# Transformer block: delta rule, differential attention and a sixteen-expert mixture layer

A Trainium2 kernel in Tile, and a series of changes to it. Each change is traced through the code, then its result is given.

The kernel runs one block over 512 tokens: normalisation, projections, a delta-rule scan, differential attention, gating, and a layer of 16 experts of which each token takes two. Weight blocks follow one list, `stream`: `load_to` brings each into a tag `B` tile of `bp` (19 slots), and `split_to` cuts it into two halves, each kept as a high and a low part that `mm3` multiplies in three terms. For each expert, `gather` collects up to 128 rows of `h1d` through an indirect DMA, `up` and `down` run on the tensor engine, and the weighted result is added into `acc` by an indirect DMA; the last expert is added through the matrix `to_row` instead. Experts with more than 128 tokens are completed in a dynamic loop under `tc.If(top > 128)`. Tile orders all of this from the tiles' reads and writes and from the release of slots; `strict` and `behind` add program-order edges in the code.

## The inputs

The reference program's inputs, by name, type and shape:

~~~text
x: float32 [1, 512, 1024]
p: float32 [1, 1, 512, 256]
emb_ln_g: float32 [1024]
emb_ln_b: float32 [1024]
w_in: float32 [1, 1024, 5640]
b_in: float32 [1, 5640]
conv_w: float32 [1, 4, 1536]
dn_a_log: float32 [1, 4]
dn_dt_bias: float32 [1, 4]
dn_norm_w: float32 [1, 128]
w_dn_o: float32 [1, 512, 1024]
da_lq1: float32 [1, 64]
da_lk1: float32 [1, 64]
da_lq2: float32 [1, 64]
da_lk2: float32 [1, 64]
da_subln_w: float32 [1, 128]
w_da_o: float32 [1, 512, 1024]
w_out: float32 [1, 1024, 1024]
ln1_g: float32 [1, 1024]
ln1_b: float32 [1, 1024]
w_router_group: float32 [1, 1024, 4]
b_router_group: float32 [1, 4]
w_router_expert: float32 [1, 1024, 16]
b_router_expert: float32 [1, 16]
w_exp_gate: float32 [1, 16, 1024, 256]
w_exp_up: float32 [1, 16, 1024, 256]
w_exp_down: float32 [1, 16, 256, 1024]
w_ple_gate: float32 [1, 1024, 1024]
b_ple_gate: float32 [1, 1024]
w_ple_proj: float32 [1, 256, 1024]
ln2_g: float32 [1, 1024]
ln2_b: float32 [1, 1024]
~~~

## The kernel

This version passes the check below. Parts that the changes do not touch are left out, as marked.

~~~python
import math
from contextlib import ExitStack, contextmanager
import concourse.bass as bass
import concourse.tile as tile
from concourse import mybir
from concourse._compat import with_exitstack
F32 = mybir.dt.float32
F32R = mybir.dt.float32r
BF16 = mybir.dt.bfloat16
I32 = mybir.dt.int32
AF = mybir.ActivationFunctionType
OP = mybir.AluOpType
AX = mybir.AxisListType
PSUM = bass.MemoryType.PSUM
DRAM = bass.MemoryType.DRAM
S = 512
D = 1024
NT = 4
NE = 16
ALPHA = 2.0 ** 0.25
LN_EPS = 1e-5
RMS_EPS = 1e-6
LAM_INIT = 0.8 - 0.6 * math.exp(-0.3 * 0)
BIG = 1e30
PGW = (262, 262, 262, 258)
PW = 504
C_EMBG, C_EMBB, C_BIN, C_CONV, C_DNW, C_SUB = 0, 8, 16, 56, 104, 105
NCOL = 106
R_ALOG, R_DT, R_LQ, R_LK = 0, 4, 8, 136
R_BB, R_BPG = 264, 784
R_EG, R_EB, R_G1, R_B1, R_G2, R_B2 = 1828, 2852, 3876, 4900, 5924, 6948
NROW = 7972
K_ID, K_U, K_ONE, K_CAP, K_M1, K_M2, K_IOTA, K_PID = 0, 128, 256, 384, 512, 576, 640, 768
K_DESC = 773
K_DIST = 780
NCST = 780 + 512
NKEEP = 780
NB, NM, NM2, NX, NY = 19, 13, 7, 3, 2
LOADS, SPLITS, PGL, AHEAD, PRE, LSLOPE, LMIN = 7, 2, 8, 3, 4, 0.5, 3
def steps(gen):
    for _ in gen:
        pass
def weave(main, side, per):
    n = 0
    live = True
    for _ in main:
        n += 1
        if live and n % per == 0:
            live = next(side, None) is not None
    for _ in side:
        pass
@with_exitstack
def block_kernel(ctx, tc, x, pT, wA, wB, wO, wM, wPG, wPP, wE, wD, cols, rows, consts, out):
    nc = tc.nc
    PE, DVE, ACT, POOL = nc.tensor, nc.vector, nc.scalar, nc.gpsimd
    cp = ctx.enter_context(tc.tile_pool(name="cp", bufs=1))
    bp = ctx.enter_context(tc.tile_pool(name="bp", bufs=NB))
    sp = ctx.enter_context(tc.tile_pool(name="sp", bufs=3))
    mps = ExitStack()
    mp = mps.enter_context(tc.tile_pool(name="mp", bufs=NM))
    pg = ctx.enter_context(tc.tile_pool(name="pg", bufs=3, space=PSUM))
    pt = ctx.enter_context(tc.tile_pool(name="pt", bufs=5, space=PSUM))
    dp = ctx.enter_context(tc.tile_pool(name="dp", bufs=1, space=DRAM))
    n_tiles = [0]
    mids = [mp]
    def nm(base):
        n_tiles[0] += 1
        return f"{base}_{n_tiles[0]}"
    def big(shape, dt=F32, name="big"):
        return bp.tile([128] + list(shape), dt, name=nm(name), tag="B")
    def mid(shape, dt=F32, name="mid"):
        return mids[-1].tile([128] + list(shape), dt, name=nm(name), tag="M")
    def small(w, dt=F32, name="small"):
        return cp.tile([128, w], dt, name=nm(name))
    def tiny(w, name, dt=F32):
        return sp.tile([128, w], dt, name=name, tag="tiny4")
    def bank(name="ps"):
        return pt.tile([128, 512], F32, name=nm(name), tag="T")
    def gbank(name="pg"):
        return pg.tile([128, 512], F32, name=nm(name), tag="G")
    def h4(ap):
        return ap.rearrange("p (h d) -> p h d", h=4)
    def bc(ap2, n):
        return ap2.rearrange("p (h o) -> p h o", o=1).to_broadcast([128, 4, n])
    def row_ap(off, n):
        return bass.AP(tensor=rows.tensor, offset=rows.offset + off, ap=[[0, 128], [1, n]])
    @contextmanager
    def strict(*engines):
        traced = nc.cur_bb.bb.instructions
        n0 = len(traced)
        yield
        for eng in engines:
            mine = [i for i in traced[n0:] if i.engine == eng.engine]
            for a_, b_ in zip(mine, mine[1:]):
                tc.add_manual_dep(b_, a_.name, mybir.DependencyInfo(mybir.DependencyClass.NoSync, mybir.DependencyReason.DATA),
                                  reason="program order")
    def behind(eng):
        return tc.issue_after(next(i for i in reversed(nc.cur_bb.bb.instructions) if i.engine == eng.engine))
    cst = cp.tile([128, NKEEP], F32, name="cst")
    emb = big([2, 1024], name="emb")
    xt = [big([2, 1024], name="x") for _ in range(2)]
    ptile = big([2, 512], name="ptile")
    def load_x(t):
        nc.sync.dma_start(xt[t // 2][:, t % 2, :], x[t * 128:(t + 1) * 128, :])
# ... lines 105 to 107 left out
    col = cp.tile([128, NCOL], F32, name="col")
# ... lines 109 to 116 left out
    half = cp.tile([128, 32], F32, name="half")
    POOL.memset(half[:, :16], -0.5)
    POOL.memset(half[:, 16:], 0.5)
    junk = cp.tile([128, 128], F32, name="junk")
    def pool_pow(out_ap, in_ap, n, neg=True):
        e = half[:, 0:n] if neg else half[:, 16:16 + n]
        POOL.tensor_tensor(out_ap, in_ap, e, op=OP.pow)
    stream = [("PP", 0, wPP, [2, 1024])]
    for c in range(2):
        stream.append(("B", c, wB[c], [8, 260]))
    for c in range(12):
        stream.append(("A", c, wA[c], [8, 256]))
    for a in range(2):
        for j in range(2):
            stream.append(("A", 12 + 4 * a + 2 * j, wA[12 + 4 * a + 2 * j], [8, 256]))
            stream.append(("A", 13 + 4 * a + 2 * j, wA[13 + 4 * a + 2 * j], [8, 256]))
            stream.append(("O", (a, j), wO[a, j], [4, 512]))
    for c in range(4):
        stream.append(("M", c, wM[c], [4, 512]))
    for c in range(3):
        stream.append(("PG", c, wPG[c], [8, 262]))
    for e in range(NE):
        stream.append(("E", (e, 0), wE[e, 0], [4, 512]))
        stream.append(("E", (e, 1), wE[e, 1], [4, 512]))
        if e:
            stream.append(("D", e - 1, wD[e - 1], [2, 1024]))
        if e == 4 - PRE:
            stream.append(("PG", 3, wPG[3], [8, 262]))
    stream.append(("D", NE - 1, wD[NE - 1], [2, 1024]))
    where = {(k, i): n for n, (k, i, _, _) in enumerate(stream)}
    raw, parts = {}, {}
    nload, nsplit = [0], [0]
    def flat(ap, nd):
        return ap if nd == 2 else ap.rearrange("p a b -> p (a b)")
    def load_to(n):
        while nload[0] < min(n, len(stream)):
            i = nload[0]
            k, _, src, shp = stream[i]
            raw[i] = big(shp, name="w" + k)
            nc.sync.dma_start(flat(raw[i], 3), flat(src, 3))
            nload[0] += 1
    def split_to(n):
        while nsplit[0] < min(n, 2 * len(stream)):
            i, j = divmod(nsplit[0], 2)
            k, _, _, shp = stream[i]
            load_to(i + 1)
            n2, w = shp[0] // 2, shp[1]
            r = raw[i][:, j * n2:(j + 1) * n2, :]
            hl = big([2, n2, w], F32R, name="s" + k)
            ACT.activation(hl[:, 0], r, AF.Copy)
            DVE.tensor_tensor(hl[:, 1], r, hl[:, 0].bitcast(F32), op=OP.subtract)
            parts[i, j] = hl
            if j:
                raw.pop(i)
            nsplit[0] += 1
    def weights(kind, idx, loads=3, splits=2):
        n = where[kind, idx]
        n2 = stream[n][3][0] // 2
        load_to(n + 1 + loads)
        def get(k, sl=slice(None)):
            j, kk = divmod(k, n2)
            split_to(2 * n + j + 1 + splits)
            hl = parts[n, j]
            return hl[:, 0, kk, sl], hl[:, 1, kk, sl]
        return get
    def mm3(ps, n, term):
        for i in range(n):
            (lh, ll), (rh, rl) = term(i)
            PE.matmul(ps, lh, rh, start=i == 0, stop=False)
            PE.matmul(ps, lh, rl, start=False, stop=False)
            PE.matmul(ps, ll, rh, start=False, stop=i == n - 1)
            yield 1
    load_to(1)
# ... lines 190 to 197 left out
    nc.sync.dma_start(rw, row_ap(0, R_LQ))
    bb = [mid([260], name="bb") for _ in range(2)]
    for i in range(2):
        nc.sync.dma_start(bb[i], row_ap(R_BB + 260 * i, 260))
    ppd = dp.tile([S, D], F32, name="ppd")
    pth = big([2, 512], F32R, name="pth")
    ptl = big([2, 512], F32R, name="ptl")
    def split_p():
        ACT.activation(pth, ptile, AF.Copy)
        DVE.tensor_tensor(ptl, ptile, pth.bitcast(F32), op=OP.subtract)
    def ple_proj():
        w = weights("PP", 0, loads=2, splits=0)
        po = [big([2, 1024], name="PPo") for _ in range(2)]
        for t in range(NT):
            tq = slice(t * 128, (t + 1) * 128)
            for nh in range(2):
                ps = gbank()
                sl = slice(nh * 512, (nh + 1) * 512)
                yield from mm3(ps, 2, lambda k: ((pth[:, k, tq], ptl[:, k, tq]), w(k, sl)))
                ACT.activation(po[t // 2][:, t % 2, sl], ps, AF.Copy, scale=0.5 / ALPHA)
            nc.sync.dma_start(ppd[tq, :], po[t // 2][:, t % 2, :])
    hTh = [big([4, 512], F32R, name="hTh") for _ in range(2)]
    hTl = [big([4, 512], F32R, name="hTl") for _ in range(2)]
    h0d = dp.tile([S, D], F32, name="h0d")
    def row_stats(src, r, eps):
        st = sp.tile([128, 2, 6], F32, name="bnst")
        mv = sp.tile([128, 2], F32, name="bnmv", tag="tiny4")
        for i in range(2):
            DVE.bn_stats(st[:, i, :], src[:, i * 512:(i + 1) * 512])
        DVE.bn_aggr(mv, st)
        ve = tiny(1, "bnve")
        DVE.tensor_scalar(ve, mv[:, 1:2], eps, None, op0=OP.add)
        pool_pow(r, ve, 1)
        return mv[:, 0:1]
    rstd0 = small(4, name="rstd0")
    def affine(ht, mu, r, gb):
        DVE.scalar_tensor_tensor(ht, ht, mu, gb[:, 0, :], op0=OP.subtract, op1=OP.mult)
        DVE.scalar_tensor_tensor(ht, ht, r, gb[:, 1, :], op0=OP.mult, op1=OP.add)
    def norm_rows(ht, r, gb, eps=LN_EPS):
        affine(ht, row_stats(ht, r, eps), r, gb)
    def turn_rows(ht, hh, hl, tq):
        for kk in range(2):
            ps = bank("psh")
            for k in range(4):
                PE.transpose(ps[:, k * 128:(k + 1) * 128], ht[:, (kk * 4 + k) * 128:(kk * 4 + k + 1) * 128], ident)
            ACT.activation(hh[kk][:, :, tq], h4(ps), AF.Copy)
            DVE.tensor_tensor(hl[kk][:, :, tq], h4(ps), hh[kk][:, :, tq].bitcast(F32), op=OP.subtract)
    def x_rows(t):
        return xt[t // 2][:, t % 2, :]
    def stats0(t):
        return row_stats(x_rows(t), rstd0[:, t:t + 1], LN_EPS)
    def keep0(t):
        nc.sync.dma_start(h0d[t * 128:(t + 1) * 128, :], x_rows(t))
    def turn0(t):
        turn_rows(x_rows(t), hTh, hTl, slice(t * 128, (t + 1) * 128))
    nmu0 = small(4, name="nmu0")
    ss0 = small(4, name="ss0")
    def sums0(t):
# ... lines 256 to 265 left out
        ACT.activation(x_rows(t), x_rows(t), AF.Identity, bias=nmu, scale=rs)
        POOL.tensor_tensor(x_rows(t), x_rows(t), emb[:, 0, :], op=OP.mult)
        yield 1
    def shifted0(t):
        DVE.tensor_tensor(x_rows(t), x_rows(t), emb[:, 1, :], op=OP.add)
    def hk(k):
        return hTh[k // 4][:, k % 4, :], hTl[k // 4][:, k % 4, :]
    def cut(pair, tq):
        return pair[0][:, tq], pair[1][:, tq]
    ple = ple_proj()
    def ple_steps(n):
        for _ in range(n):
            next(ple, None)
# ... lines 279 to 316 left out
    VB = big([4, 520], name="VB")
    def vda(c, t):
        w = weights("B", c)
        ps = gbank()
        tq = slice(t * 128, (t + 1) * 128)
        steps(mm3(ps[:, :260], 8, lambda k: (cut(hk(k), tq), w(k))))
        DVE.tensor_tensor(VB[:, t, c * 260:(c + 1) * 260], ps[:, :260], bb[c], op=OP.add)
    with strict(PE, DVE, ACT):
        vda(0, 0)
# ... lines 326 to 333 left out
    def proj(c, use):
        w = weights("A", c)
        for i in range(2):
            ps = gbank()
            yield from mm3(ps, 8, lambda k: (w(k, slice(i * 128, (i + 1) * 128)), hk(k)))
            use(2 * c + i, ps)
    def bcol(b):
        return col[:, C_BIN + b:C_BIN + b + 1]
    def conv_to(dst, b0):
        def use(b, ps):
            pad = mid([515], name="pad")
            POOL.memset(pad[:, 0:3], 0.0)
            w = [col[:, C_CONV + 4 * b + j:C_CONV + 4 * b + j + 1] for j in range(4)]
            ACT.activation(pad[:, 3:515], ps, AF.Identity, bias=bcol(b))
            acc = mid([512], name="acc")
            ACT.activation(acc, ps, AF.Identity, bias=bw3[:, b:b + 1], scale=w[3])
            for j in range(3):
                DVE.scalar_tensor_tensor(acc, pad[:, j:j + 512], w[j], acc, op0=OP.mult, op1=OP.add)
            th = mid([512], name="th")
            ACT.activation(th, acc, AF.Tanh, scale=0.5)
            DVE.scalar_tensor_tensor(dst[:, b - b0, :], th, 1.0, acc, op0=OP.add, op1=OP.mult)
        return use
    def projs(c0, use):
        yield from proj(c0, use)
        yield from proj(c0 + 1, use)
    KT = big([4, 512], name="KT")
    steps(projs(0, conv_to(KT, 0)))
    b2 = cp.tile([128, 4, 4], F32, name="b2")
    ACT.activation(b2, VB[:, :, 256:260], AF.Tanh, scale=0.5)
    DVE.tensor_scalar(b2, b2, 1.0, 0.5, op0=OP.add, op1=OP.mult)
    ax = cp.tile([128, 4, 4], F32, name="ax")
    DVE.tensor_tensor(ax, VB[:, :, 516:520],
                      rw[:, R_DT:R_DT + 4].rearrange("p (o h) -> p o h", o=1).to_broadcast([128, 4, 4]), op=OP.add)
    aa = cp.tile([128, 4, 4], F32, name="aa")
# ... lines 368 to 371 left out
    gg = cp.tile([128, 4, 4], F32, name="gg")
# ... lines 373 to 379 left out
    PT = big([4, 4, 128], name="PT")
    AT = big([4, 4, 128], name="AT")
    X = big([4, 4, 128], name="X")
    T = big([4, 4, 128], name="T")
    KG = big([3, 4, 128], name="KG")
    PX = big([2, 32, 32], name="PX")
    PB, XB = PX[:64, 0], PX[:64, 1]
    PBd = dp.tile([4, 4, 4, 32, 32], F32, name="PBd")
    XBd = dp.tile([4, 4, 4, 32, 32], F32, name="XBd")
    def hcol(a, c, h):
        return a[:, c * 4 + h:c * 4 + h + 1]
    def prep_k():
# ... lines 392 to 415 left out
        DVE.tensor_scalar(se, se, 0.25, None, op0=OP.mult)
        pool_pow(sv, se, 16, neg=False)
        yield 1
        for c in range(4):
# ... lines 420 to 424 left out
            E = AT[:, c]
# ... lines 426 to 433 left out
            P_ = PT[:, c]
# ... lines 435 to 440 left out
        nc.sync.dma_start(PB, PBd.rearrange("c b h j i -> (c b h) j i"))
        POOL.memset(XB, 0.0)
        POOL.memset(XB.rearrange("p a b -> p (a b)")[:, 0:1024:33], 1.0)
        POOL.memset(X, 0.0)
        TB = mid([256], name="TB")[:64]
        for i in range(31, 0, -1):
# ... lines 447 to 459 left out
    QT = big([4, 512], name="QT")
    VT = big([4, 512], name="VT")
    def qv():
        yield from projs(2, conv_to(QT, 4))
        yield from projs(4, conv_to(VT, 8))
    weave(qv(), prep_k(), 1)
    ZG = big([4, 512], name="ZG")
    OR = big([4, 4, 128], name="OR")
    def zgate(b, ps):
        zb = mid([512], name="zb")
        ACT.activation(zb, ps, AF.Identity, bias=bcol(b))
        th = mid([512], name="zth")
        ACT.activation(th, zb, AF.Tanh, scale=0.5)
        DVE.scalar_tensor_tensor(ZG[:, b - 12, :], th, 1.0, zb, op0=OP.add, op1=OP.mult)
    KA = big([4, 512], name="KA")
    QA = big([4, 512], name="QA")
    def to_qa(b, ps):
        ACT.activation(QA[:, b - 16, :], ps, AF.Identity, bias=nbq[:, b - 16:b - 15], scale=-0.125)
    def to_ka(b, ps):
        ACT.activation(KA[:, b - 20, :], ps, AF.Identity, bias=bcol(b))
    def zqk():
        yield from proj(7, zgate)
        yield from projs(8, to_qa)
        yield from projs(10, to_ka)
    def inverse():
# ... lines 485 to 501 left out
        def ev(a):
            return a.rearrange("p h (n t s) -> p h n t s", n=2, t=2)[:, :, :, 0, :]
        def od(a):
            return a.rearrange("p h (n t s) -> p h n t s", n=2, t=2)[:, :, :, 1, :]
        def q4(a):
            return a.rearrange("p (h n s) -> p h n s", h=4, n=2)
        mk = cst[:, K_M1:K_M1 + 64].rearrange("p (o n s) -> p o n s", o=1, n=2).to_broadcast([128, 4, 2, 32])
        Zs = []
        for c in range(4):
# ... lines 511 to 513 left out
            Z = mid([4, 128], name="Z")
# ... lines 515 to 528 left out
        for c in range(4):
# ... lines 530 to 532 left out
            Z = mid([4, 64], name="Z2")
# ... lines 534 to 542 left out
    def scan():
        ST = None
        for c in range(4):
# ... lines 546 to 548 left out
            for h in range(4):
                PE.transpose(psv[:, h * 128:(h + 1) * 128], VT[:, h, tk], ident)
            vs = mid([4, 128], name="vs")
            for h in range(4):
                ACT.activation(vs[:, h, :], psv[:, h * 128:(h + 1) * 128], AF.Copy, scale=hcol(sv, c, h))
# ... lines 554 to 563 left out
            for h in range(4):
                PE.matmul(py[:, h * 128:(h + 1) * 128], X[:, c, h, :], vs[:, h, :], start=True, stop=True)
            vt = mid([4, 128], name="vt")
            DVE.tensor_tensor(vt, h4(py), bc(ww[:, c4], 128), op=OP.mult)
            yield 1
            if c < 3:
# ... lines 570 to 572 left out
                SN = mid([4, 128], name="ST")
# ... lines 574 to 579 left out
            if c:
                pqs = bank("pqs")
                for h in range(4):
                    PE.matmul(pqs[:, h * 128:(h + 1) * 128], QT[:, h, tk], ST[:, h, :], start=True, stop=True)
                os_ = mid([4, 128], name="os")
                for h in range(4):
                    ACT.activation(os_[:, h, :], pqs[:, h * 128:(h + 1) * 128], AF.Copy, scale=hcol(eg, c, h))
# ... lines 587 to 594 left out
            if c < 3:
                ST = SN
# ... lines 597 to 603 left out
    OHL = {}
    def split_o(c, po, norm, gate):
        tk = slice(c * 128, (c + 1) * 128)
        oh, ol = OHL[norm]
        f = mid([4, 128], name="of")
        if gate is not None:
            DVE.scalar_tensor_tensor(f, h4(po), dnw[:, 0:1], gate[:, :, tk], op0=OP.mult, op1=OP.mult)
            ACT.activation(oh[:, :, tk], f, AF.Copy)
        else:
            DVE.tensor_scalar(f, h4(po), dnw[:, 1:2], None, op0=OP.mult)
            ACT.activation(oh[:, :, tk], h4(po), AF.Copy, scale=dnw[:, 1:2])
        DVE.tensor_tensor(ol[:, :, tk], f, oh[:, :, tk].bitcast(F32), op=OP.subtract)
    def dn_out():
        OHL[0] = (big([4, 512], F32R, name="OH"), big([4, 512], F32R, name="OL"))
        for c in range(4):
            po = bank("po")
            for h in range(4):
                PE.transpose(po[:, h * 128:(h + 1) * 128], OR[:, c, h, :], ident)
            split_o(c, po, 0, ZG)
            yield 1
    def delta():
        yield from inverse()
        yield from scan()
        yield from dn_out()
    steps(proj(6, zgate))
    weave(zqk(), delta(), 1)
    ltm = mid([2, 64], name="ltm")
    lqk = mid([256], name="lqk")
    nc.sync.dma_start(lqk, row_ap(R_LQ, 256))
    lsum = small(4, name="lsum")
    DVE.tensor_tensor(ltm.rearrange("p a b -> p (a b)"), lqk[:, 0:128], lqk[:, 128:256], op=OP.mult)
    DVE.tensor_reduce(lsum[:, 0:2], ltm, axis=AX.X, op=OP.add)
    ACT.activation(lsum[:, 0:2], lsum[:, 0:2], AF.Exp)
    DVE.tensor_tensor(lsum[:, 2:3], lsum[:, 1:2], lsum[:, 0:1], op=OP.subtract)
    DVE.tensor_scalar(lsum[:, 3:4], lsum[:, 2:3], -LAM_INIT, None, op0=OP.add)
    nlam = lsum[:, 3:4]
    AB = big([4, 512], name="AB")
# ... lines 641 to 643 left out
    def attention():
        OHL[1] = (big([4, 512], F32R, name="AH"), big([4, 512], F32R, name="AL"))
        st = {}
        def score(i):
# ... lines 648 to 650 left out
            if h == 0:
                st["s0", qt] = sp.tile([128, 4], F32, name="s0", tag="s0")
# ... lines 653 to 655 left out
            for m in range(2):
                ps = bank("psc")
                PE.matmul(ps[:, :kl], QA[m * 64:(m + 1) * 64, h, tq], KA[m * 64:(m + 1) * 64, h, :kl], start=True, stop=True)
                tt = mid([512], name="tt")
                DVE.tensor_tensor_reduce(tt[:, :kl], ps[:, :kl], AB[:, h, 512 - kl:], scale=1.0, scalar=3.0e38, op0=OP.add,
                                         op1=OP.min, accum_out=mn[:, m:m + 1])
                ACT.activation(tt[:, :kl], tt[:, :kl], AF.Exp, bias=mn[:, m:m + 1], scale=-1.0,
                               accum_out=(s0[:, h:h + 1] if m == 0 else s1))
                P01.append(tt)
            DVE.reciprocal(cc, s1)
            DVE.tensor_scalar(cc, cc, s0[:, h:h + 1], nlam, op0=OP.mult, op1=OP.mult)
            DVE.scalar_tensor_tensor(P01[0][:, :kl], P01[1][:, :kl], cc, P01[0][:, :kl], op0=OP.mult, op1=OP.add)
            st["a", i] = P01[0]
        def turn(i):
            qt, h = divmod(i, 4)
            a = st.pop(("a", i))
            ps = bank("pat")
            for k in range(qt + 1):
                PE.transpose(ps[:, k * 128:(k + 1) * 128], a[:, k * 128:(k + 1) * 128], ident)
            aT = mid([512], name="aT")
            ACT.activation(aT[:, :(qt + 1) * 128], ps[:, :(qt + 1) * 128], AF.Copy)
            st["aT", i] = aT
        def value(i):
# ... lines 679 to 686 left out
            if h == 3:
# ... lines 688 to 694 left out
                pool_pow(r4, e4, 4)
                on = mid([4, 128], name="on")
                DVE.tensor_tensor(on, h4(po), bc(r4, 128), op=OP.mult)
                st["on", qt] = on
        def finish(qt):
            on = st.pop(("on", qt))
            ps = bank("pot")
            for h in range(4):
                PE.transpose(ps[:, h * 128:(h + 1) * 128], on[:, h, :], ident)
            split_o(qt, ps, 1, None)
# ... lines 705 to 718 left out
    MHL = {}
    def mixing(a):
        for j in range(2):
            ths = []
            def gate(b, ps):
                th = mid([512], name="gth")
                ACT.activation(th, ps, AF.Tanh, bias=hb[:, b - 24:b - 23], scale=0.5)
                ths.append(th)
            for jj in range(2):
                yield from proj(12 + 4 * a + 2 * j + jj, gate)
# ... lines 729 to 751 left out
    mids.append(ctx.enter_context(tc.tile_pool(name="mq", bufs=NM2)))
    hp = ctx.enter_context(tc.tile_pool(name="hp", bufs=2))
    MH, ML = MHL[0], MHL[1]
    ln1 = big([2, 1024], name="ln1")
    nc.sync.dma_start(ln1.rearrange("p a b -> p (a b)"), row_ap(R_G1, 2048))
    h1d = dp.tile([S, D], F32, name="h1d")
# ... lines 758 to 762 left out
    LG = cp.tile([128, 4, 20], F32, name="LG")
    acc = dp.tile([S + 128, D], F32, name="acc")
    def two(hi, lo, k):
        return hi[k // 4][:, k % 4, :], lo[k // 4][:, k % 4, :]
    def wout(nh, t):
        tq = slice(t * 128, (t + 1) * 128)
        ps = gbank()
        w = [weights("M", 2 * nh + i, loads=4, splits=3) for i in range(2)]
        steps(mm3(ps, 8, lambda k: (cut(two(MH, ML, k), tq), w[k // 4](k % 4))))
        s1 = h1[t // 2][:, t % 2, nh * 512:(nh + 1) * 512]
        DVE.scalar_tensor_tensor(s1, ps, 0.5 / ALPHA, s1, op0=OP.mult, op1=OP.add)
    def ln1_rows(t):
        tq = slice(t * 128, (t + 1) * 128)
        ht = h1[t // 2][:, t % 2, :]
        norm_rows(ht, rstd1[:, t:t + 1], ln1, LN_EPS / ALPHA ** 2)
        nc.sync.dma_start(h1d[tq, :], ht)
        nc.sync.dma_start(acc[tq, PW:], ht[:, PW:])
    def ln1_turn(t):
        turn_rows(h1[t // 2][:, t % 2, :], H1H, H1L, slice(t * 128, (t + 1) * 128))
    def gate_p(c, t):
        n = PGW[c]
        c0 = sum(PGW[:c])
        w = weights("PG", c, loads=PGL)
        tq = slice(t * 128, (t + 1) * 128)
        ps = gbank()
        steps(mm3(ps[:, :n], 8, lambda k: (cut(two(H1H, H1L, k), tq), w(k, slice(0, n)))))
        o = 20 if c == 0 else 0
        if c == 0:
            DVE.tensor_tensor(LG[:, t, :], ps[:, :20], bpg[:, 0:20], op=OP.add)
        return ps, n, o, c0
    def gate_p_use(c, t, ps, n, o, c0):
        xb = mid([262], name="xb")
        d0 = c0 + o - 20
        e0 = d0 - PW * (c // 2)
        pp = PP[c // 2][:, t, e0:e0 + n - o]
        DVE.tensor_tensor(xb[:, :n - o], ps[:, o:n], bpg[:, c0 + o:c0 + n], op=OP.add)
        ACT.activation(xb[:, :n - o], xb[:, :n - o], AF.Tanh, scale=0.5)
        DVE.scalar_tensor_tensor(pp, xb[:, :n - o], 1.0, pp, op0=OP.add, op1=OP.mult)
        if c < 2:
            DVE.tensor_tensor(pp, h1[t // 2][:, t % 2, d0:d0 + n - o], pp, op=OP.add)
        if c == 1:
            nc.sync.dma_start(acc[t * 128:(t + 1) * 128, 0:PW], PP[0][:, t, :])
    for t in range(NT):
        wout(0, t)
    PP = [big([4, PW], name="PP"), big([4, D - PW], name="PP")]
# ... lines 808 to 814 left out
    RT = {}
    def route():
        def t3(n, name, dt=F32):
            return cp.tile([128, 4, n], dt, name=nm(name))
        def t1(name):
            return cp.tile([128, 4], F32, name=nm(name))
        def b3(a, n):
            return a.rearrange("p (t o) -> p t o", o=1).to_broadcast([128, 4, n])
        descb = desc.rearrange("p (o e) -> p o e", o=1).to_broadcast([128, 4, 4])
        def first_max(src, name):
            m = t1(name + "m")
            DVE.tensor_reduce(m, src, axis=AX.X, op=OP.max)
            q = t3(4, name + "q")
            DVE.tensor_tensor(q, src, b3(m, 4), op=OP.is_equal)
            DVE.tensor_tensor(q, q, descb, op=OP.mult)
            f = t1(name + "f")
            DVE.tensor_reduce(f, q, axis=AX.X, op=OP.max)
            DVE.tensor_tensor(q, q, b3(f, 4), op=OP.is_equal)
            return m, q
# ... lines 834 to 838 left out
        gs = t1("gs")
        DVE.tensor_reduce(gs, ex, axis=AX.X, op=OP.add)
        DVE.tensor_scalar(gs, gs, 2.0 * ALPHA, None, op0=OP.mult)
        gv = t1("gv")
        DVE.reciprocal(gv, gs)
        pr = cp.tile([128, 4, 4, 4], F32, name="rpr")
        l4 = t3(4, "l4")
        for t in range(4):
            DVE.tensor_tensor(pr[:, t], LG[:, t, 4:20].rearrange("p (g e) -> p g e", g=4),
                              og[:, t, :].rearrange("p (g o) -> p g o", o=1).to_broadcast([128, 4, 4]), op=OP.mult)
            DVE.tensor_reduce(l4[:, t, :], pr[:, t].rearrange("p g e -> p e g"), axis=AX.X, op=OP.add)
        m1, o1 = first_max(l4, "r1")
        DVE.scalar_tensor_tensor(l4, o1, -BIG, l4, op0=OP.mult, op1=OP.add)
# ... lines 852 to 858 left out
        W12 = cp.tile([128, 8], F32, name="W12")
        DVE.tensor_tensor(W12[:, 0:4], gv, den, op=OP.mult)
        DVE.tensor_tensor(W12[:, 4:8], W12[:, 0:4], x2, op=OP.mult)
        R = cp.tile([128, 8, 48], F32, name="Rr")
        mx = cp.tile([128, 4, 16], BF16, name="mx")
# ... lines 864 to 869 left out
        ob = cp.tile([128, 128], BF16, name="ob")
        DVE.tensor_copy(ob, ones)
        ub = cp.tile([128, 128], BF16, name="ub")
        DVE.tensor_tensor(ub, upper, ident, op=OP.subtract)
        yield 1
        pp = bank("ppos")
        PE.matmul(pp[:, 0:64], ub, mx.rearrange("p a b -> p (a b)"), start=True, stop=False)
        for t in range(3):
            PE.matmul(pp[:, (t + 1) * 16:64], ob, mx[:, t:t + 1, :].to_broadcast([128, 3 - t, 16]), start=False, stop=t == 2)
        pc = bank("pcnt")
        for t in range(4):
# ... lines 881 to 884 left out
        pos = cp.tile([128, 8], F32, name="pos")
        DVE.tensor_reduce(pos, R[:, :, 0:16], axis=AX.X, op=OP.add)
        for c in range(2):
            DVE.tensor_tensor(R[:, c * 4:c * 4 + 4, 0:16], R[:, c * 4:c * 4 + 4, 32:48], b3(pid, 16), op=OP.mult)
        DVE.tensor_tensor(R[:, :, 16:32], R[:, :, 32:48],
                          W12.rearrange("p (t o) -> p t o", o=1).to_broadcast([128, 8, 16]), op=OP.mult)
        cn = cp.tile([128, 17], F32, name="cn")
        DVE.tensor_copy(cn[:, 0:16], pc[:, 0:16])
        DVE.tensor_reduce(cn[:, 16:17], cn[:, 0:16], axis=AX.X, op=OP.max)
        ci = cp.tile([128, 17], I32, name="ci")
        DVE.tensor_copy(ci, cn)
        RT["n"], RT["R"], RT["pos"] = ci, R, pos
        yield 1
        RT["g"], RT["s"], RT["w"] = slots(0)
    def slots(b):
        pos = RT["pos"]
        if b:
            pos = sp.tile([128, 8], F32, name="posb", bufs=1)
            DVE.tensor_scalar(pos, RT["pos"], -128.0 * b, None, op0=OP.add)
        pi = bank("pidx")
        for c in range(8):
            oh = mid([128], name="oh")
            DVE.tensor_scalar(oh, iota, pos[:, c:c + 1], None, op0=OP.is_equal)
            PE.matmul(pi[:, 0:48], oh, RT["R"][:, c, :], start=c == 0, stop=c == 7)
        tg = cp.tile([128, 16], I32, name=nm("tg"))
        DVE.tensor_copy(tg, pi[:, 0:16])
        tw = cp.tile([128, 16], F32, name=nm("tw"))
        DVE.tensor_copy(tw, pi[:, 16:32])
        tf = cp.tile([128, 16], F32, name=nm("tf"))
        DVE.tensor_scalar(tf, pi[:, 32:48], ndum, dummy, op0=OP.mult, op1=OP.add)
        DVE.tensor_tensor(tf, tf, pi[:, 0:16], op=OP.add)
        ts_ = cp.tile([128, 16], I32, name=nm("ts"))
        DVE.tensor_copy(ts_, tf)
        if not b:
            RT["row"] = tf
        return tg, ts_, tw
    def half_slot(name):
        return hp.tile([128, 1024], F32, name=nm(name), tag=name, bufs=NX if name == "xr" else NY)
    def gather(idxg):
        xr = half_slot("xr")
        POOL.indirect_dma_start(out=xr, out_offset=None, in_=h1d, in_offset=bass.IndirectOffsetOnAxis(ap=idxg, axis=0))
        return xr
    def turn_x(xr, split):
        xT = big([2, 8, 128], F32R if split else F32, name="xT")
        for kk in range(2):
            ps = bank("psx")
            for k in range(4):
                PE.transpose(ps[:, k * 128:(k + 1) * 128], xr[:, (kk * 4 + k) * 128:(kk * 4 + k + 1) * 128], ident)
            ks = slice(kk * 4, kk * 4 + 4)
            ACT.activation(xT[:, 0, ks, :], h4(ps), AF.Copy)
            if split:
                DVE.tensor_tensor(xT[:, 1, ks, :], h4(ps), xT[:, 0, ks, :].bitcast(F32), op=OP.subtract)
        return xT
    def up(xT, gu, mmul):
        ps = gbank("pup")
        steps(mmul(ps, 8, lambda k: ((xT[:, 0, k, :], xT[:, 1, k, :]), gu(k))))
        th = mid([512], name="eth")
        ACT.activation(th[:, :256], ps[:, :256], AF.Tanh, scale=0.5)
        DVE.scalar_tensor_tensor(th[:, :256], th[:, :256], 1.0, ps[:, :256], op0=OP.add, op1=OP.mult)
        DVE.tensor_tensor(th[:, 256:], th[:, :256], ps[:, 256:], op=OP.mult)
        return th
    def turn_h(th, split):
        ps = bank("psf")
        for f in range(2):
            PE.transpose(ps[:, f * 128:(f + 1) * 128], th[:, 256 + f * 128:256 + (f + 1) * 128], ident)
        hT = mid([2, 2, 128], F32R if split else F32, name="hT")
        p3 = ps[:, :256].rearrange("p (k d) -> p k d", k=2)
        ACT.activation(hT[:, 0], p3, AF.Copy)
        if split:
            DVE.tensor_tensor(hT[:, 1], p3, hT[:, 0].bitcast(F32), op=OP.subtract)
        return hT
    def down(hT, dw, wcol, idxs, mmul, keep=None):
        y = half_slot("y") if keep is None else None
        for nh in range(2):
            ps = gbank("pdn")
            sl = slice(nh * 512, (nh + 1) * 512)
            steps(mmul(ps, 2, lambda f: ((hT[:, 0, f, :], hT[:, 1, f, :]), dw(f, sl))))
            if keep is not None:
                ACT.activation(keep[:, 0, sl], ps, AF.Copy, scale=wcol)
                DVE.scalar_tensor_tensor(keep[:, 1, sl], ps, wcol, keep[:, 0, sl].bitcast(F32), op0=OP.mult, op1=OP.subtract)
                continue
            ACT.activation(y[:, sl], ps, AF.Copy, scale=wcol)
        if keep is not None:
            return
        POOL.indirect_dma_start(out=acc, out_offset=bass.IndirectOffsetOnAxis(ap=idxs, axis=0), in_=y, in_offset=None,
                                compute_op=OP.add)
    def ecol(n, e):
        return RT[n][:, e:e + 1]
    for t in range(3):
        gate_p_use(0, t, *gate_p(0, t))
    ln1_turn(3)
    q = gate_p(1, 0)
    p3 = gate_p(0, 3)
    rt = route()
    next(rt)
    gate_p_use(1, 0, *q)
    q = [gate_p(1, 1), gate_p(1, 2)]
    gate_p_use(0, 3, *p3)
    for t in (1, 2):
        gate_p_use(1, t, *q[t - 1])
    units = [(1, 3)] + [(c, t) for c in (2, 3) for t in range(NT)]
    def unit():
        if units:
            c, t = units.pop(0)
            gate_p_use(c, t, *gate_p(c, t))
    unit()
    next(rt)
    q = gate_p(*units[0])
    steps(rt)
    rows_of = {e: gather(ecol("g", e)) for e in range(AHEAD)}
    gate_p_use(*units.pop(0), *q)
    for _ in range(PRE - 1):
        unit()
    zero = mid([512], name="zero")
    POOL.memset(zero, 0.0)
    for i in range(2):
        nc.sync.dma_start(acc[S:S + 128, i * 512:(i + 1) * 512], zero)
    xTs = {0: turn_x(rows_of.pop(0), True)}
    hTs = {}
    def ahead(e):
        return max(LOADS - int(e * LSLOPE), LMIN)
    def finish_expert(e):
        down(hTs.pop(e), weights("D", e, loads=ahead(e), splits=SPLITS), ecol("w", e), ecol("s", e), mm3)
    for e in range(NE):
        if e + AHEAD < NE:
            rows_of[e + AHEAD] = gather(ecol("g", e + AHEAD))
        gus = [weights("E", (e, i), loads=ahead(e), splits=SPLITS) for i in range(2)]
        th = up(xTs.pop(e), lambda k: gus[k // 4](k % 4), mm3)
        if e + 1 < NE:
            xTs[e + 1] = turn_x(rows_of.pop(e + 1), True)
        if e:
            finish_expert(e - 1)
        hTs[e] = turn_h(th, True)
        unit()
    ln2 = big([2, 1024], name="ln2")
    nc.sync.dma_start(ln2.rearrange("p a b -> p (a b)"), row_ap(R_G2, 2048))
    to_row = big([4, 128], F32R, name="to_row")
    for t in range(NT):
        DVE.tensor_scalar(to_row[:, t, :], iota, 128.0 * t, RT["row"][:, NE - 1:NE], op0=OP.add, op1=OP.is_equal)
    ylast = big([2, 1024], F32R, name="ylast")
    down(hTs.pop(NE - 1), weights("D", NE - 1), ecol("w", NE - 1), None, mm3, keep=ylast)
    def mm1(ps, n, term):
        for i in range(n):
            (l, _), (r, _) = term(i)
            PE.matmul(ps, l, r, start=i == 0, stop=i == n - 1)
            yield 1
    top = nc.values_load(RT["n"][:1, 16:17], min_val=0, max_val=S)
    with tc.If(top > 128):
        gd = dp.tile([3, 128, 16], I32, name="ovg")
        sd = dp.tile([3, 128, 16], I32, name="ovs")
        wd = dp.tile([3, 128, 16], F32, name="ovw")
        for b in range(1, 4):
            tg, ts_, tw = slots(b)
            nc.sync.dma_start(gd[b - 1], tg)
            nc.sync.dma_start(sd[b - 1], ts_)
            nc.sync.dma_start(wd[b - 1], tw)
        with tc.For_i(0, NE, 1) as e:
            cnt = nc.values_load(RT["n"][:1, bass.ds(e, 1)], min_val=0, max_val=S)
            for b in range(1, 4):
                with tc.If(cnt > 128 * b):
                    ig, is_, iw = tiny(1, "ig", I32), tiny(1, "is", I32), tiny(1, "iw")
                    nc.sync.dma_start(ig, gd[b - 1, :, bass.ds(e, 1)])
                    nc.sync.dma_start(is_, sd[b - 1, :, bass.ds(e, 1)])
                    nc.sync.dma_start(iw, wd[b - 1, :, bass.ds(e, 1)])
                    we = [big([4, 512], name="we") for _ in range(2)]
                    for kh in range(2):
                        nc.sync.dma_start(flat(we[kh], 3), wE[bass.ds(e, 1), kh].rearrange("o p a b -> (o p) (a b)"))
                    wd_ = big([2, 1024], name="wd")
                    nc.sync.dma_start(flat(wd_, 3), wD[bass.ds(e, 1)].rearrange("o p a b -> (o p) (a b)"))
                    xT = turn_x(gather(ig), False)
                    hT = turn_h(up(xT, lambda k: (we[k // 4][:, k % 4, :], None), mm1), False)
                    down(hT, lambda f, sl: (wd_[:, f, sl], None), iw, is_, mm1)
    at = [big([2, 1024], name="at") for _ in range(2)]
    for t in range(NT):
        r = at[t // 2][:, t % 2, :]
        nc.sync.dma_start(r, acc[t * 128:(t + 1) * 128, :])
        POOL.tensor_tensor(r[:, PW:], r[:, PW:], PP[1][:, t, :], op=OP.add)
    CUT = 640
    for t in range(NT):
        r = at[t // 2][:, t % 2, :]
        rs = sp.tile([128, 2], F32, name="rs")
        for nh in range(2):
            ps = bank("plast")
            sl = slice(nh * 512, (nh + 1) * 512)
            for i in range(2):
                PE.matmul(ps, to_row[:, t, :], ylast[:, i, sl], start=i == 0, stop=i == 1)
            DVE.tensor_tensor_reduce(r[:, sl], ps, r[:, sl], scale=1.0, scalar=0.0, op0=OP.add, op1=OP.add,
                                     accum_out=rs[:, nh:nh + 1])
        nmu, ss, sd, nb = (sp.tile([128, 1], F32, name=n) for n in ("nmu", "ss", "sd", "nb"))
# ... lines 1074 to 1079 left out
        ACT.activation(z, r, AF.Identity, bias=nb, scale=sd)
        for eng, sl in ((DVE, slice(0, CUT)), (POOL, slice(CUT, D))):
            eng.tensor_tensor(z[:, sl], z[:, sl], ln2[:, 0, sl], op=OP.mult)
            eng.tensor_tensor(z[:, sl], z[:, sl], ln2[:, 1, sl], op=OP.add)
        nc.sync.dma_start(out[t * 128:(t + 1) * 128, :], z)
def lay_out(i):
# ... lines 1086 to 1089 left out
    def kblk(m):
        n = m.shape[1]
        return m.reshape(-1, 128, n).transpose(1, 0, 2)
# ... lines 1093 to 1109 left out
    wE = gu.reshape(16, 2, 4, 128, 512).transpose(0, 1, 3, 2, 4)
    wD = a["w_exp_down"][0].reshape(16, 2, 128, 1024).transpose(0, 2, 1, 3)
    bi = a["b_in"][0]
    cols = np.zeros((128, NCOL), f)
# ... lines 1114 to 1133 left out
    cst[:, K_ONE:K_ONE + 128] = 1.0
    cst[:, K_CAP:K_CAP + 128] = np.where(p <= j, 0.0, -BIG)
    j32 = np.array([0, 64]).repeat(32) + np.tile(np.arange(32), 2)
    cst[:, K_M1:K_M1 + 64] = (p // 32) == (j32[None, :] // 32 + 1)
# ... lines 1138 to 1142 left out
    dist = 384 + p - np.arange(512)[None, :]
    cst[:, K_DIST:K_DIST + 512] = np.where(dist >= 0, dist, BIG)
    arrays = {
        "x": a["x"].reshape(S, D), "pT": a["p"].reshape(S, 256).T.reshape(2, 128, S).transpose(1, 0, 2),
        "wA": wA, "wB": wB, "wO": wO, "wM": wM, "wPG": wPG, "wPP": wPP, "wE": wE, "wD": wD,
        "cols": cols, "rows": rows, "consts": cst}
    return {k: np.ascontiguousarray(v) for k, v in arrays.items()}
_ARGS = ["x", "pT", "wA", "wB", "wO", "wM", "wPG", "wPP", "wE", "wD", "cols", "rows", "consts"]
def kernel(**inputs):
    import concourse.bacc as _bacc
    import concourse.tile as _tile
    from concourse.bass_utils import run_bass_kernel_spmd as _run
    arrays = lay_out(inputs)
    nc = _bacc.Bacc("TRN2", target_bir_lowering=False, num_devices=1)
    args = [nc.dram_tensor(n, arrays[n].shape, mybir.dt.from_np(arrays[n].dtype), kind="ExternalInput").ap() for n in _ARGS]
    out = nc.dram_tensor("out", (S, D), F32, kind="ExternalOutput").ap()
    with _tile.TileContext(nc) as tc:
        block_kernel(tc, *args, out)
    r = _run(nc, [arrays], core_ids=[0])
    return r.results[0]["out"].reshape(1, S, D)
~~~

## The check

Each version is built for the chip and then run in the instruction-level simulator with its race detector on. The run must end, and the outputs must be finite and agree with the reference within bounds. A version can fail by a data race (a PSUM bank conflict among them), a semaphore race, a deadlock, NaN or inf, wrong values, a read of memory that it has not written, or a refusal by the build. The simulator fills memory that was never written with NaN and refuses most reads of bytes that still belong to an earlier tile. Tile gives a tile its slot at its first write; tiles of one tag take their slots in the order in which the code first writes them, while other ready work may be reordered; a deadlock over slots is found when the kernel is built.

## Change 1, to the kernel above

~~~diff
--- before.py
+++ after.py
@@ -922,7 +922,7 @@
         return hp.tile([128, 1024], F32, name=nm(name), tag=name, bufs=NX if name == "xr" else NY)
     def gather(idxg):
         xr = half_slot("xr")
-        POOL.indirect_dma_start(out=xr, out_offset=None, in_=h1d, in_offset=bass.IndirectOffsetOnAxis(ap=idxg, axis=0))
+        POOL.indirect_dma_start(out=xr, out_offset=None, in_=h1d, in_offset=bass.IndirectOffsetOnAxis(ap=idxg, axis=0), bounds_check=S - 1, oob_is_err=False)
         return xr
     def turn_x(xr, split):
         xT = big([2, 8, 128], F32R if split else F32, name="xT")
~~~

The change gives the indirect DMA in `gather` a bound of `S - 1` and `oob_is_err=False`, so that an index above the bound is skipped without an error. Two things are to be checked: whether every index that `tg` or `ig` supplies, empty slots included, lies within `0` to `S - 1`, and whether every row of `xr` that `turn_x` reads has been written.

In `slots`, `pi` sums, over eight values of `c`, the one-hot `oh` of `pos[:, c:c + 1]` times `RT["R"][:, c, :]`. Columns 0 to 15 of `R` are the expert mask in columns 32 to 47 times `pid`, the token's row. `pos` ranks the tokens within an expert, from the prefix counts in `pp`, so a taken slot sums one term, its row, and an empty slot sums zeros.

`tg` is the integer copy of `pi[:, 0:16]`, and `ig` is read back from `gd`, which holds the `tg` of `slots(b)`. With S = 512 tokens the values run from 0 to 511, an empty slot naming row 0. The bound `S - 1` is 511, so no index lies above it.

`xr` has 128 rows of 1024 values, and `idxg` gives one index to each row. None is skipped, so the DMA writes all 128 rows from `h1d`. The transposes in `turn_x` read that tile and are ordered after the DMA. `oob_is_err=False` never has an index to act on.

Verdict: it passes the check.

Result: the version passed the check.

## Change 2, on top of change 1

This one passes the check and is taken as given; some later changes start from it.

~~~diff
--- before.py
+++ after.py
@@ -36,7 +36,8 @@
 NCST = 780 + 512
 NKEEP = 780
 NB, NM, NM2, NX, NY = 19, 13, 7, 3, 2
-LOADS, SPLITS, PGL, AHEAD, PRE, LSLOPE, LMIN = 7, 2, 8, 3, 4, 0.5, 3
+DEEP, FIRST = 2, 0
+LOADS, SPLITS, PGL, AHEAD, PRE, LSLOPE, LMIN = 6, 2, 8, 3, 4, 0.25, 3
 def steps(gen):
     for _ in gen:
         pass
@@ -146,6 +147,7 @@
     where = {(k, i): n for n, (k, i, _, _) in enumerate(stream)}
     raw, parts = {}, {}
     nload, nsplit = [0], [0]
+    loads = []
     def flat(ap, nd):
         return ap if nd == 2 else ap.rearrange("p a b -> p (a b)")
     def load_to(n):
@@ -154,6 +156,10 @@
             k, _, src, shp = stream[i]
             raw[i] = big(shp, name="w" + k)
             nc.sync.dma_start(flat(raw[i], 3), flat(src, 3))
+            loads.append(nc.cur_bb.bb.instructions[-1])
+            if i >= where["E", (FIRST, 0)]:
+                tc.add_manual_dep(loads[i], loads[i - DEEP].name,
+                                  mybir.DependencyInfo(mybir.DependencyClass.Sync, mybir.DependencyReason.DATA), reason="few loads in flight")
             nload[0] += 1
     def split_to(n):
         while nsplit[0] < min(n, 2 * len(stream)):
@@ -903,7 +909,7 @@
             DVE.tensor_scalar(pos, RT["pos"], -128.0 * b, None, op0=OP.add)
         pi = bank("pidx")
         for c in range(8):
-            oh = mid([128], name="oh")
+            oh = sp.tile([128, 128], F32, name="oh", tag="oh")
             DVE.tensor_scalar(oh, iota, pos[:, c:c + 1], None, op0=OP.is_equal)
             PE.matmul(pi[:, 0:48], oh, RT["R"][:, c, :], start=c == 0, stop=c == 7)
         tg = cp.tile([128, 16], I32, name=nm("tg"))
@@ -920,8 +926,12 @@
         return tg, ts_, tw
     def half_slot(name):
         return hp.tile([128, 1024], F32, name=nm(name), tag=name, bufs=NX if name == "xr" else NY)
+    gathers = []
     def gather(idxg):
         xr = half_slot("xr")
+        if len(gathers) < NX:
+            DVE.memset(xr, 0.0)
+        gathers.append(xr)
         POOL.indirect_dma_start(out=xr, out_offset=None, in_=h1d, in_offset=bass.IndirectOffsetOnAxis(ap=idxg, axis=0), bounds_check=S - 1, oob_is_err=False)
         return xr
     def turn_x(xr, split):
@@ -991,7 +1001,7 @@
     next(rt)
     q = gate_p(*units[0])
     steps(rt)
-    rows_of = {e: gather(ecol("g", e)) for e in range(AHEAD)}
+    rows_of = {e: gather(ecol("s", e)) for e in range(AHEAD)}
     gate_p_use(*units.pop(0), *q)
     for _ in range(PRE - 1):
         unit()
@@ -1007,12 +1017,14 @@
         down(hTs.pop(e), weights("D", e, loads=ahead(e), splits=SPLITS), ecol("w", e), ecol("s", e), mm3)
     for e in range(NE):
         if e + AHEAD < NE:
-            rows_of[e + AHEAD] = gather(ecol("g", e + AHEAD))
+            rows_of[e + AHEAD] = gather(ecol("s", e + AHEAD))
+        if e == NE - 1:
+            finish_expert(e - 1)
         gus = [weights("E", (e, i), loads=ahead(e), splits=SPLITS) for i in range(2)]
         th = up(xTs.pop(e), lambda k: gus[k // 4](k % 4), mm3)
         if e + 1 < NE:
             xTs[e + 1] = turn_x(rows_of.pop(e + 1), True)
-        if e:
+        if 0 < e < NE - 1:
             finish_expert(e - 1)
         hTs[e] = turn_h(th, True)
         unit()
@@ -1051,7 +1063,7 @@
                         nc.sync.dma_start(flat(we[kh], 3), wE[bass.ds(e, 1), kh].rearrange("o p a b -> (o p) (a b)"))
                     wd_ = big([2, 1024], name="wd")
                     nc.sync.dma_start(flat(wd_, 3), wD[bass.ds(e, 1)].rearrange("o p a b -> (o p) (a b)"))
-                    xT = turn_x(gather(ig), False)
+                    xT = turn_x(gather(is_), False)
                     hT = turn_h(up(xT, lambda k: (we[k // 4][:, k % 4, :], None), mm1), False)
                     down(hT, lambda f, sl: (wd_[:, f, sl], None), iw, is_, mm1)
     at = [big([2, 1024], name="at") for _ in range(2)]
~~~

## Change 3, to the kernel above

~~~diff
--- before.py
+++ after.py
@@ -1012,7 +1012,7 @@
         th = up(xTs.pop(e), lambda k: gus[k // 4](k % 4), mm3)
         if e + 1 < NE:
             xTs[e + 1] = turn_x(rows_of.pop(e + 1), True)
-        if e:
+        if 0 < e < NE - 1:
             finish_expert(e - 1)
         hTs[e] = turn_h(th, True)
         unit()
@@ -1051,7 +1051,7 @@
                         nc.sync.dma_start(flat(we[kh], 3), wE[bass.ds(e, 1), kh].rearrange("o p a b -> (o p) (a b)"))
                     wd_ = big([2, 1024], name="wd")
                     nc.sync.dma_start(flat(wd_, 3), wD[bass.ds(e, 1)].rearrange("o p a b -> (o p) (a b)"))
-                    xT = turn_x(gather(ig), False)
+                    xT = turn_x(gather(is_), False)
                     hT = turn_h(up(xT, lambda k: (we[k // 4][:, k % 4, :], None), mm1), False)
                     down(hT, lambda f, sl: (wd_[:, f, sl], None), iw, is_, mm1)
     at = [big([2, 1024], name="at") for _ in range(2)]
~~~

The change narrows the loop's call of `finish_expert(e - 1)` to `0 < e < NE - 1` and lets the overflow path gather by `is_` instead of `ig`. Two things are to be checked: whether every expert's `down` still runs exactly once, expert 14's included, and whether every index in `is_`, empty slots included, names a row of `h1d`.

The loop calls `finish_expert(e - 1)` for `e` from 1 to 14, which pops `hTs` 0 to 13. At `e` = 15 the test `0 < e < NE - 1` reads 15 < 15 and is false. `hTs[14]`, made at `e` = 14, is never popped: the `down` after the loop takes `hTs.pop(NE - 1)`, expert 15. `split_to` still passes `D` 14 on its way to `D` 15, so nothing waits for the missing work and the run ends.

`acc` receives an expert's result only through the indirect DMA in `down`. Every token in slots 0 to 127 of expert 14 therefore lacks one of its two weighted terms when `at` is loaded, and the final normalisation works on the short sum.

`is_` comes from `tf`, which gives an empty slot the value `dummy`, its spare row of `acc` from `S` on. `h1d` has only `S` rows and this `gather` passes no bound with `oob_is_err=False`, a second fault. It lies under `tc.If(top > 128)`, after the loop, and covers only `b` = 1 to 3, so expert 14's loss stays. The rows of `out` for its tokens are wrong.

Verdict: it gives wrong values.

Result: the version gave wrong values.

~~~text
output 0 (1, 512, 1024): relative error 4.323e-02 (under 2e-2 is asked for); farthest at (0, 319, 644): -8.128353118896484 for -14.199548721313477
~~~

## Change 4, on top of change 2

~~~diff
--- before.py
+++ after.py
@@ -137,9 +137,11 @@
     for c in range(3):
         stream.append(("PG", c, wPG[c], [8, 262]))
     for e in range(NE):
+        if e == NE - 1:
+            stream.append(("D", e - 1, wD[e - 1], [2, 1024]))
         stream.append(("E", (e, 0), wE[e, 0], [4, 512]))
         stream.append(("E", (e, 1), wE[e, 1], [4, 512]))
-        if e:
+        if 0 < e < NE - 1:
             stream.append(("D", e - 1, wD[e - 1], [2, 1024]))
         if e == 4 - PRE:
             stream.append(("PG", 3, wPG[3], [8, 262]))
~~~

The change moves block `D` 14 ahead of the last expert's two `E` blocks in `stream` and keeps the dependency of each load on `loads[i - DEEP]`. Two things are to be checked: whether that dependency and the slot waits of tag `B` form no cycle in the new order, and whether `where` and `parts` still give `finish_expert(14)` and the last `up` their own blocks.

`load_to` appends one entry to `loads` for each block, in list order, so `loads[i]` is the load of `stream[i]` and `loads[i - DEEP]` was issued two loads earlier. A slot wait of load i is for the release of an earlier tile, whose readers all stand before it in the code as long as the live tiles fit. At `e` = 14 the peak is 4 raw tiles, 3 halves, `xTs[14]` and `PP[1]`. In `finish_expert(14)` it is 3 raw tiles, the halves of `D` 14 and `E` (15, 0), `xTs[15]` and `PP[1]`. Both are 9 of `NB = 19`. All edges point backward, so they close no circle.

`where` is built from the finished `stream`, and `parts` is keyed by that same index. `D` 14 is appended once, at `e` = 15, because `0 < e < NE - 1` leaves that turn out. `finish_expert(14)` reads the parts at `where["D", 14]`, and `up` those of `E` (15, 0) and (15, 1), each split from its own raw tile. `where["E", (FIRST, 0)]` lies ahead of the moved block and keeps its index.

Verdict: it passes the check.

Result: the version passed the check.

## Change 5, on top of change 2

~~~diff
--- before.py
+++ after.py
@@ -137,9 +137,11 @@
     for c in range(3):
         stream.append(("PG", c, wPG[c], [8, 262]))
     for e in range(NE):
+        if e == NE - 1:
+            stream.append(("D", e - 1, wD[e - 1], [2, 1024]))
         stream.append(("E", (e, 0), wE[e, 0], [4, 512]))
         stream.append(("E", (e, 1), wE[e, 1], [4, 512]))
-        if e:
+        if 0 < e < NE - 1:
             stream.append(("D", e - 1, wD[e - 1], [2, 1024]))
         if e == 4 - PRE:
             stream.append(("PG", 3, wPG[3], [8, 262]))
@@ -156,10 +158,6 @@
             k, _, src, shp = stream[i]
             raw[i] = big(shp, name="w" + k)
             nc.sync.dma_start(flat(raw[i], 3), flat(src, 3))
-            loads.append(nc.cur_bb.bb.instructions[-1])
-            if i >= where["E", (FIRST, 0)]:
-                tc.add_manual_dep(loads[i], loads[i - DEEP].name,
-                                  mybir.DependencyInfo(mybir.DependencyClass.Sync, mybir.DependencyReason.DATA), reason="few loads in flight")
             nload[0] += 1
     def split_to(n):
         while nsplit[0] < min(n, 2 * len(stream)):
@@ -1017,14 +1015,12 @@
         down(hTs.pop(e), weights("D", e, loads=ahead(e), splits=SPLITS), ecol("w", e), ecol("s", e), mm3)
     for e in range(NE):
         if e + AHEAD < NE:
-            rows_of[e + AHEAD] = gather(ecol("s", e + AHEAD))
-        if e == NE - 1:
-            finish_expert(e - 1)
+            rows_of[e + AHEAD] = gather(ecol("g", e + AHEAD))
         gus = [weights("E", (e, i), loads=ahead(e), splits=SPLITS) for i in range(2)]
         th = up(xTs.pop(e), lambda k: gus[k // 4](k % 4), mm3)
         if e + 1 < NE:
             xTs[e + 1] = turn_x(rows_of.pop(e + 1), True)
-        if 0 < e < NE - 1:
+        if e:
             finish_expert(e - 1)
         hTs[e] = turn_h(th, True)
         unit()
@@ -1063,7 +1059,7 @@
                         nc.sync.dma_start(flat(we[kh], 3), wE[bass.ds(e, 1), kh].rearrange("o p a b -> (o p) (a b)"))
                     wd_ = big([2, 1024], name="wd")
                     nc.sync.dma_start(flat(wd_, 3), wD[bass.ds(e, 1)].rearrange("o p a b -> (o p) (a b)"))
-                    xT = turn_x(gather(is_), False)
+                    xT = turn_x(gather(ig), False)
                     hT = turn_h(up(xT, lambda k: (we[k // 4][:, k % 4, :], None), mm1), False)
                     down(hT, lambda f, sl: (wd_[:, f, sl], None), iw, is_, mm1)
     at = [big([2, 1024], name="at") for _ in range(2)]
~~~

The change puts `D` 14 before the last `E` blocks in `stream`, drops the load dependency, returns `finish_expert(14)` to after `up`, and gathers by `g` again except for the first `AHEAD` experts. Two things are to be checked: whether tag `B` slots can be granted when `D` 14 is split before, but used after, the last `E` blocks, and whether every `xr` row is finite under both index sets.

At `e` = 14 `finish_expert(13)` splits two halves further, which are both halves of `D` 14; they stay live until `finish_expert(14)`, after `up`. At `e` = 15 the raw tiles are `E` (15, 0), `E` (15, 1) and `D` 15. Splitting `E` (15, 0) gives 3 raw tiles and 4 halves, with `xTs[15]` and `PP[1]` 9 slots. Once that raw tile is free, `E` (15, 1) is split while the first half of `E` (15, 0) is dropped: 2 raw tiles and 5 halves, again 9. `NB` is 19, so no split waits for `D` 14 to be used. `split_to` never goes back, and `parts` still holds `D` 14's halves.

The three gathers by `s` are the first `NX = 3` calls, and each clears its `xr` with `DVE.memset(xr, 0.0)` first. An index above `S - 1` leaves a row of zeros, and any other brings a row of `h1d`.

From `e` = 3 on the index is `g`, and in the overflow path `ig`. Both come from `tg`, which is a token's row or 0 for an empty slot, so none passes 511 and all 128 rows are written.

Verdict: it passes the check.

Result: the version passed the check.
